# Indexer-key duplication moved from a PE matmul to Vector copies, with extra matmuls appended at the end of the PE stream

A Trainium2 kernel in raw Bass, reviewed for correctness before it was run.

## The reference

~~~python
import math
import jax
import jax.numpy as jnp
from jax import lax
import numpy as np
D_MODEL = 1024
BATCH = 1
SEQ = 256
DEPTH = 4
DEC_BATCH = 8
DEC_SEQ = 16
PAST_LEN = 128
CHUNK = 64
N_META = 16
N_MIXERS = 3
N_A = (DEPTH + N_MIXERS - 1) // N_MIXERS
N_B = (DEPTH + N_MIXERS - 2) // N_MIXERS
N_C = DEPTH // N_MIXERS
N_HEADS = 16
N_KV_HEADS = 4
HEAD_DIM = D_MODEL // N_HEADS
GROUP = N_HEADS // N_KV_HEADS
IDX_HEADS = 8
IDX_DIM = 64
TOP_K_MAX = 256
Q_BLOCK = 128
NEG_INF = -1e30
N_BUCKETS = 32
MAX_DISTANCE = 128
D_RNN = D_MODEL
LRU_BLOCKS = 4
LRU_BLOCK = D_RNN // LRU_BLOCKS
CONV_B = 4
LRU_C = 8.0
CONV_C = 3
D_FF = -(-8 * D_MODEL // (3 * 256)) * 256
RMS_EPS = 1e-6
kernel_name = "hybrid_dsa_rglru_shortconv_stream_step"
def rmsnorm(x, g):
    xf = x.astype(jnp.float32)
    y = xf * lax.rsqrt(jnp.mean(xf * xf, axis=-1, keepdims=True) + RMS_EPS)
    return (y * g.astype(jnp.float32)).astype(x.dtype)
def swiglu(x, w_gate, w_up, w_down):
    return (jax.nn.silu(x @ w_gate) * (x @ w_up)) @ w_down
def rel_bucket(rel):
    nb = N_BUCKETS // 2
    max_exact = nb // 2
    ret = jnp.where(rel > 0, nb, 0)
    n = jnp.abs(rel)
    nf = jnp.maximum(n, 1).astype(jnp.float32)
    large = max_exact + (jnp.log(nf / max_exact) / math.log(MAX_DISTANCE / max_exact)
                         * (nb - max_exact)).astype(jnp.int32)
    large = jnp.minimum(large, nb - 1)
    return ret + jnp.where(n < max_exact, n, large)
def causal_dwconv(x, buf, w):
    xe = jnp.concatenate([buf, x], axis=1)
    y = lax.conv_general_dilated(xe, w[:, None, :], window_strides=(1,), padding='VALID',
                                 dimension_numbers=('NWC', 'WIO', 'NWC'),
                                 feature_group_count=x.shape[-1])
    return y, xe[:, xe.shape[1] - (w.shape[0] - 1):]
def attend_block(qb, qib, wib, qp, qc, ks, vs, kis, k_pos, k_chunk, rel_table, n_sel):
    nq = qb.shape[0]
    s_idx = jnp.einsum('qhd,sd->qhs', qib, kis).astype(jnp.float32) * IDX_DIM ** -0.5
    score = jnp.einsum('qh,qhs->qs', wib.astype(jnp.float32), jax.nn.relu(s_idx))
    adm = k_chunk[None, :] <= qc[:, None]
    score = jnp.where(adm, score, -jnp.inf)
    _, idx = lax.top_k(score, n_sel)
    ok = jnp.take_along_axis(adm, idx, axis=1)
    kg = ks[idx]
    vg = vs[idx]
    qg = qb.reshape(nq, N_KV_HEADS, GROUP, HEAD_DIM)
    logits = jnp.einsum('qgrd,qkgd->qgrk', qg, kg).astype(jnp.float32) * HEAD_DIM ** -0.5
    bias = rel_table[rel_bucket(k_pos[idx] - qp[:, None])]
    logits = logits + bias.reshape(nq, n_sel, N_KV_HEADS, GROUP).transpose(0, 2, 3, 1).astype(jnp.float32)
    logits = jnp.where(ok[:, None, None, :], logits, NEG_INF)
    p = jax.nn.softmax(logits, axis=-1).astype(vg.dtype)
    return jnp.einsum('qgrk,qkgd->qgrd', p, vg).reshape(nq, N_HEADS * HEAD_DIM)
def mixer_a(xn, past_k, past_v, past_ki, q_pos, q_chunk, k_pos, k_chunk, n_sel,
            w_q, w_k, w_v, w_o, w_iq, w_ik, w_iw, rel_table):
    bn, t, _ = xn.shape
    q = (xn @ w_q).reshape(bn, t, N_HEADS, HEAD_DIM)
    k_new = (xn @ w_k).reshape(bn, t, N_KV_HEADS, HEAD_DIM)
    v_new = (xn @ w_v).reshape(bn, t, N_KV_HEADS, HEAD_DIM)
    qi = (xn @ w_iq).reshape(bn, t, IDX_HEADS, IDX_DIM)
    ki_new = xn @ w_ik
    wi = (xn @ w_iw) * IDX_HEADS ** -0.5
    if past_k is None:
        k_all, v_all, ki_all = k_new, v_new, ki_new
    else:
        k_all = jnp.concatenate([past_k, k_new], axis=1)
        v_all = jnp.concatenate([past_v, v_new], axis=1)
        ki_all = jnp.concatenate([past_ki, ki_new], axis=1)
    qblk = min(Q_BLOCK, t)
    nb = -(-t // qblk)
    pad = nb * qblk - t
    def to_blocks(a):
        a = jnp.pad(a, [(0, 0), (0, pad)] + [(0, 0)] * (a.ndim - 2))
        return a.reshape((bn, nb, qblk) + a.shape[2:])
    qpos_b = jnp.pad(q_pos, (0, pad), mode='edge').reshape(nb, qblk)
    qch_b = jnp.pad(q_chunk, (0, pad), mode='edge').reshape(nb, qblk)
    def per_seq(args):
        qs, qis, wis, ks, vs, kis = args
        return lax.map(lambda blk: attend_block(blk[0], blk[1], blk[2], blk[3], blk[4], ks, vs, kis,
                                                k_pos, k_chunk, rel_table, n_sel),
                       (qs, qis, wis, qpos_b, qch_b))
    o = lax.map(per_seq, (to_blocks(q), to_blocks(qi), to_blocks(wi), k_all, v_all, ki_all))
    o = o.reshape(bn, nb * qblk, N_HEADS * HEAD_DIM)[:, :t]
    return o @ w_o, k_new, v_new, ki_new
def lru_combine(left, right):
    a1, b1 = left
    a2, b2 = right
    return a1 * a2, a2 * b1 + b2
def mixer_b(xn, conv_buf, h0, w_y, b_y, w_x, b_x, conv_w, conv_b, w_r, b_r, w_i, b_i, lam, w_out, b_out):
    bn, t, _ = xn.shape
    y_branch = jax.nn.gelu(xn @ w_y + b_y)
    xb = xn @ w_x + b_x
    xc, new_buf = causal_dwconv(xb, conv_buf, conv_w)
    xc = xc + conv_b
    xblk = xc.reshape(bn, t, LRU_BLOCKS, LRU_BLOCK)
    r = jax.nn.sigmoid(jnp.einsum('btni,nij->btnj', xblk, w_r).reshape(bn, t, D_RNN) + b_r)
    ig = jax.nn.sigmoid(jnp.einsum('btni,nij->btnj', xblk, w_i).reshape(bn, t, D_RNN) + b_i)
    log_a = -LRU_C * r.astype(jnp.float32) * jax.nn.softplus(-lam.astype(jnp.float32))
    a = jnp.exp(log_a)
    u = jnp.sqrt(-jnp.expm1(2.0 * log_a)) * (ig * xc).astype(jnp.float32)
    u = u.at[:, 0].add(a[:, 0] * h0.astype(jnp.float32))
    _, h = lax.associative_scan(lru_combine, (a, u), axis=1)
    out = (h.astype(xn.dtype) * y_branch) @ w_out + b_out
    return out, h[:, -1].astype(xn.dtype), new_buf
def mixer_c(xn, conv_buf, w_in, conv_w, w_out):
    bg, cg, xx = jnp.split(xn @ w_in, 3, axis=-1)
    conv, new_buf = causal_dwconv(cg * xx, conv_buf, conv_w)
    return (bg * conv) @ w_out, new_buf
def trunk(x, past, q_pos, q_chunk, k_pos, k_chunk, n_sel, weights):
    (rel_bias, norm_mix, norm_ffn, norm_final,
     a_wq, a_wk, a_wv, a_wo, a_wiq, a_wik, a_wiw,
     b_wy, b_by, b_wx, b_bx, b_conv_w, b_conv_b, b_wr, b_br, b_wi, b_bi, b_lam, b_wo, b_bo,
     c_win, c_conv_w, c_wo, f_wg, f_wu, f_wd) = weights
    past_k, past_v, past_ki, past_h, past_cb, past_cc = past
    bn = x.shape[0]
    new_k, new_v, new_ki, new_h, new_cb, new_cc = [], [], [], [], [], []
    for l in range(DEPTH):
        s = l // N_MIXERS
        xn = rmsnorm(x, norm_mix[l])
        if l % N_MIXERS == 0:
            pk = None if past_k is None else past_k[s]
            pv = None if past_v is None else past_v[s]
            pki = None if past_ki is None else past_ki[s]
            out, kn, vn, kin = mixer_a(xn, pk, pv, pki, q_pos, q_chunk, k_pos, k_chunk, n_sel,
                                       a_wq[s], a_wk[s], a_wv[s], a_wo[s], a_wiq[s], a_wik[s], a_wiw[s],
                                       rel_bias)
            new_k.append(kn)
            new_v.append(vn)
            new_ki.append(kin)
        elif l % N_MIXERS == 1:
            h0 = jnp.zeros((bn, D_RNN), x.dtype) if past_h is None else past_h[s]
            cb = jnp.zeros((bn, CONV_B - 1, D_RNN), x.dtype) if past_cb is None else past_cb[s]
            out, hn, cbn = mixer_b(xn, cb, h0, b_wy[s], b_by[s], b_wx[s], b_bx[s], b_conv_w[s], b_conv_b[s],
                                   b_wr[s], b_br[s], b_wi[s], b_bi[s], b_lam[s], b_wo[s], b_bo[s])
            new_h.append(hn)
            new_cb.append(cbn)
        else:
            cc = jnp.zeros((bn, CONV_C - 1, D_MODEL), x.dtype) if past_cc is None else past_cc[s]
            out, ccn = mixer_c(xn, cc, c_win[s], c_conv_w[s], c_wo[s])
            new_cc.append(ccn)
        x = x + out
        x = x + swiglu(rmsnorm(x, norm_ffn[l]), f_wg[l], f_wu[l], f_wd[l])
    return (rmsnorm(x, norm_final), jnp.stack(new_k), jnp.stack(new_v), jnp.stack(new_ki),
            jnp.stack(new_h), jnp.stack(new_cb), jnp.stack(new_cc))
def setup_inputs(seed: int = 0) -> dict:
    key = jax.random.key(seed)
    ks = iter(jax.random.split(key, 48))
    def nrm(shape, scale=1.0):
        return jax.random.normal(next(ks), shape, jnp.float32) * scale
    def gain(shape):
        return 1.0 + nrm(shape, 0.02)
    d = D_MODEL
    u = jax.random.uniform(next(ks), (N_B, D_RNN), jnp.float32, minval=0.9, maxval=0.999)
    sa = u ** (1.0 / LRU_C)
    lam = jnp.log(sa) - jnp.log1p(-sa)
    return {
        "x_prompt": nrm((BATCH, SEQ, d)),
        "x_sample": nrm((DEC_BATCH, DEC_SEQ, d)),
        "cache_k": nrm((N_A, DEC_BATCH, PAST_LEN, N_KV_HEADS, HEAD_DIM)),
        "cache_v": nrm((N_A, DEC_BATCH, PAST_LEN, N_KV_HEADS, HEAD_DIM)),
        "cache_kidx": nrm((N_A, DEC_BATCH, PAST_LEN, IDX_DIM)),
        "state_h": nrm((N_B, DEC_BATCH, D_RNN), 0.5),
        "state_conv_b": nrm((N_B, DEC_BATCH, CONV_B - 1, D_RNN)),
        "state_conv_c": nrm((N_C, DEC_BATCH, CONV_C - 1, d)),
        "meta_tokens": nrm((N_META, d)),
        "rel_bias": nrm((N_BUCKETS, N_HEADS), 0.5),
        "norm_mix": gain((DEPTH, d)),
        "norm_ffn": gain((DEPTH, d)),
        "norm_final": gain((d,)),
        "a_wq": nrm((N_A, d, N_HEADS * HEAD_DIM), d ** -0.5),
        "a_wk": nrm((N_A, d, N_KV_HEADS * HEAD_DIM), d ** -0.5),
        "a_wv": nrm((N_A, d, N_KV_HEADS * HEAD_DIM), d ** -0.5),
        "a_wo": nrm((N_A, N_HEADS * HEAD_DIM, d), (N_HEADS * HEAD_DIM) ** -0.5),
        "a_wiq": nrm((N_A, d, IDX_HEADS * IDX_DIM), d ** -0.5),
        "a_wik": nrm((N_A, d, IDX_DIM), d ** -0.5),
        "a_wiw": nrm((N_A, d, IDX_HEADS), d ** -0.5),
        "b_wy": nrm((N_B, d, D_RNN), d ** -0.5),
        "b_by": nrm((N_B, D_RNN), 0.02),
        "b_wx": nrm((N_B, d, D_RNN), d ** -0.5),
        "b_bx": nrm((N_B, D_RNN), 0.02),
        "b_conv_w": nrm((N_B, CONV_B, D_RNN), CONV_B ** -0.5),
        "b_conv_b": nrm((N_B, D_RNN), 0.02),
        "b_wr": nrm((N_B, LRU_BLOCKS, LRU_BLOCK, LRU_BLOCK), LRU_BLOCK ** -0.5),
        "b_br": nrm((N_B, D_RNN), 0.02),
        "b_wi": nrm((N_B, LRU_BLOCKS, LRU_BLOCK, LRU_BLOCK), LRU_BLOCK ** -0.5),
        "b_bi": nrm((N_B, D_RNN), 0.02),
        "b_lam": lam,
        "b_wo": nrm((N_B, D_RNN, d), D_RNN ** -0.5),
        "b_bo": nrm((N_B, d), 0.02),
        "c_win": nrm((N_C, d, 3 * d), d ** -0.5),
        "c_conv_w": nrm((N_C, CONV_C, d), CONV_C ** -0.5),
        "c_wo": nrm((N_C, d, d), d ** -0.5),
        "f_wg": nrm((DEPTH, d, D_FF), d ** -0.5),
        "f_wu": nrm((DEPTH, d, D_FF), d ** -0.5),
        "f_wd": nrm((DEPTH, D_FF, d), D_FF ** -0.5),
    }
def reference(x_prompt, x_sample, cache_k, cache_v, cache_kidx, state_h, state_conv_b, state_conv_c,
              meta_tokens, rel_bias, norm_mix, norm_ffn, norm_final,
              a_wq, a_wk, a_wv, a_wo, a_wiq, a_wik, a_wiw,
              b_wy, b_by, b_wx, b_bx, b_conv_w, b_conv_b, b_wr, b_br, b_wi, b_bi, b_lam, b_wo, b_bo,
              c_win, c_conv_w, c_wo, f_wg, f_wu, f_wd):
    weights = (rel_bias, norm_mix, norm_ffn, norm_final,
               a_wq, a_wk, a_wv, a_wo, a_wiq, a_wik, a_wiw,
               b_wy, b_by, b_wx, b_bx, b_conv_w, b_conv_b, b_wr, b_br, b_wi, b_bi, b_lam, b_wo, b_bo,
               c_win, c_conv_w, c_wo, f_wg, f_wu, f_wd)
    bp, seq, _ = x_prompt.shape
    pos_p = jnp.arange(N_META + seq, dtype=jnp.int32)
    chunk_p = jnp.where(pos_p < N_META, -1, (pos_p - N_META) // CHUNK)
    meta = jnp.broadcast_to(meta_tokens.astype(x_prompt.dtype)[None], (bp, N_META, D_MODEL))
    xp = jnp.concatenate([meta, x_prompt], axis=1)
    yp, k_p, v_p, ki_p, h_p, cb_p, cc_p = trunk(xp, (None, None, None, None, None, None),
                                                pos_p, chunk_p, pos_p, chunk_p,
                                                min(TOP_K_MAX, seq // 4), weights)
    y_prompt = yp[:, N_META:]
    past_len = cache_k.shape[2]
    dec_seq = x_sample.shape[1]
    k_pos_s = jnp.arange(past_len + dec_seq, dtype=jnp.int32)
    k_chunk_s = k_pos_s // CHUNK
    q_pos_s = past_len + jnp.arange(dec_seq, dtype=jnp.int32)
    q_chunk_s = q_pos_s // CHUNK
    y_sample, k_s, v_s, ki_s, h_s, cb_s, cc_s = trunk(
        x_sample, (cache_k, cache_v, cache_kidx, state_h, state_conv_b, state_conv_c),
        q_pos_s, q_chunk_s, k_pos_s, k_chunk_s, min(TOP_K_MAX, (past_len + dec_seq) // 4), weights)
    return (y_prompt, y_sample, k_p, v_p, ki_p, h_p, cb_p, cc_p, k_s, v_s, ki_s, h_s, cb_s, cc_s)
_drawn_inputs = setup_inputs
def setup_inputs(seed=0):
    import zlib
    import numpy as np
    out = dict(_drawn_inputs(seed))
    spreads = {}
    factors = {'norm_final': 2.728, 'b_by': 2.94, 'b_br': 6.708, 'b_bi': 6.093}
    for name, (base, spread) in spreads.items():
        noise = np.random.default_rng([zlib.crc32(name.encode()), seed]).standard_normal(out[name].shape)
        drawn = base * np.exp(spread * noise) if base else spread * noise
        out[name] = jnp.asarray(drawn.astype(out[name].dtype))
    for name, factor in factors.items():
        out[name] = (out[name] * factor).astype(out[name].dtype)
    return out
~~~

## The kernel before

This version passed the check below.

Parts that the change does not touch are left out, as marked.

~~~python
from contextlib import ExitStack
import numpy as np
import concourse.bass as bass
from concourse import mybir
F32 = mybir.dt.float32
F32R = mybir.dt.float32r
BF16 = mybir.dt.bfloat16
ALU = mybir.AluOpType
ACT = mybir.ActivationFunctionType
D = 1024
CH = D // 128
META, SEQ = 16, 256
NP_TOK = META + SEQ
NB, NQ, PAST = 8, 16, 128
T = NP_TOK + NB * NQ
S0 = NP_TOK
DEPTH, FF = 4, 2816
FCH = FF // 128
HEADS, KVH, HD = 16, 4, 64
IH = 8
CHUNK = 64
EPS = 1e-6
KEYS_S = PAST + NQ
KEYS_A = META + 2 * CHUNK
KEYS_B = NP_TOK
TOPK_P, TOPK_S = 64, 36
ROUNDS_P = TOPK_P // 8
PAD_S = -TOPK_S % 8
ROUNDS_S = (TOPK_S + PAD_S) // 8
REL = NP_TOK - 1
RELW = REL + 128
TAKEN, INADM, DUMMY = -2.0 ** 127, -2.0 ** 126, 2.0 ** 126
MASKED = -1e30
RING = 4
AHEAD = 3
U_ATTN, U_REC, U_CONV, U_FFN = 25, 28, 32, 44 + 24
MIX = [U_ATTN, U_REC, U_CONV, U_ATTN]
UNIT0 = [sum(MIX[:l]) + l * U_FFN for l in range(DEPTH)]
NU = UNIT0[3] + MIX[3] + U_FFN
T_ATTN, T_REC, T_CONV, T_FFN = 33, 8 + 8 + 8, 24 + 8, 44 + 8
MIXT = [T_ATTN, T_REC, T_CONV, T_ATTN]
TILE0 = [sum(MIXT[:l]) + l * T_FFN for l in range(DEPTH)]
REC = [("x", 0), ("x", 1), ("x", 2), ("x", 3), ("x", 4), ("x", 5), ("g", 0), ("x", 6), ("x", 7), ("g", 1),
# ... lines 44 to 47 left out
WARM_UP, TAIL_BUSY = 17, 5
(P_NMIX, P_NFFN, P_NFIN, P_BY, P_BX, P_CW, P_CB, P_BR, P_BI, P_LAM, P_BO, P_CC) = (
    0, 4, 8, 9, 10, 11, 15, 16, 17, 18, 19, 20)
NPAR = 23
C_ID, C_DUP, C_D16, C_BSEL = 0, 128, 256, 272
NCONST = 280
BUCKET_FROM = [0, 1, 2, 3, 4, 5, 6, 7, 8, 12, 16, 23, 32, 46, 64, 91]
# ... lines 55 to 62 left out
XC_P, XC_S = 3 + NP_TOK, 3 + NQ
XCW = XC_P + NB * XC_S
CC_P, CC_S = 2 + NP_TOK, 2 + NQ
CCW = CC_P + NB * CC_S
LAYER_OF_A = [0, 3]
U_WO, U_WO_R = 17, 20
# ... lines 69 to 78 left out
GROUPS = [core_groups(a) for a in range(2)]
ITEMS = [[it for g in GROUPS[a] for it in g] for a in range(2)]
N_IT = [len(i) for i in ITEMS]
IB = [0, N_IT[0]]
GROUP_OF = [[g for g, its in enumerate(GROUPS[a]) for _ in its] for a in range(2)]
LAST = [[max(n for n, h in enumerate(GROUP_OF[a]) if h == g) for g in range(len(GROUPS[a]))] for a in range(2)]
GB = [0, len(GROUPS[0])]
PROMPT = [[n for n, it in enumerate(ITEMS[a]) if it[0] == "prompt"] for a in range(2)]
PB = [0, len(PROMPT[0])]
# ... lines 88 to 101 left out
USE, N_USE = zip(*[turn_uses(a) for a in range(2)])
UB = [0, N_USE[0]]
# ... lines 104 to 110 left out
FB = [0, fours(0, len(GROUPS[0]))]
SLOT_COL = (0, 256, 128, 384)
def samples(a, g):
    return sum(its[0][0] == 'sample' for its in GROUPS[a][:g])
SB = [0, samples(0, len(GROUPS[0]))]
# ... lines 116 to 129 left out
OUT, N_OUT = zip(*[out_groups(a) for a in range(2)])
OB = [0, N_OUT[0]]
LAG_NORM, LAG_TURN, LAG_COPY, LAG_PV, LAG_HI, LAG_LO = 1, 3, 4, 5, 6, 7
WO_TAIL = 9
Q_LATE = 8
# ... lines 135 to 144 left out
DENSE = [dense_steps(a) for a in range(2)]
OPENING = (11, 18, 20, 22)
def step_of(a, k, b):
    return next(n for n, blocks in enumerate(DENSE[a]) if (k, b) in blocks)
def program(nc, w_all, x_t, params, consts, rel_t, st_b, st_h, st_c, ck_t, cki_t, cv,
            y_t, k_t, v_t, ki_t, h_o, cb_o, cc_o):
    ctx = ExitStack()
    with ctx:
# ... lines 153 to 171 left out
        def sem(name):
            return ctx.enter_context(nc.semaphore(name))
# ... lines 174 to 214 left out
        R = Region(rh, hbytes)
# ... lines 216 to 229 left out
        R = Region(rb, buf_bytes)
# ... lines 231 to 234 left out
        NR = 4
# ... lines 236 to 244 left out
        R = Region(rtemp, 4 * T * 4)
        NL = 5
# ... lines 247 to 252 left out
        R = Region(rh, hbytes)
# ... lines 254 to 262 left out
        R = Region(rh, hbytes)
# ... lines 264 to 268 left out
        bank = [ctx.enter_context(nc.psum_tensor(f"bank{n}", [128, 512], F32)) for n in range(8)]
        scratch = nc.dram_tensor("rel_scratch", (HEADS, RELW), F32, kind="Internal").ap()
# ... lines 271 to 360 left out
        FED = []
# ... lines 362 to 376 left out
        OUTS = [6, 6 + 2, 6 + 2 + 1, 6 + 2 + 1 + 6]
# ... lines 378 to 439 left out
        def _(pool):
# ... lines 441 to 448 left out
            def load_core(a):
                pool.dma_start(bias_p[:], bass.AP(scratch.tensor, offset=RELW - 1 - (REL - META - 128) - (NP_TOK - 1),
                                                  ap=[[1, 128], [RELW, HEADS], [1, NP_TOK]])).then_inc(in_bias, 16)
                for pr in range(2):
                    pool.dma_start(bias_s[:, pr, :], bass.AP(scratch.tensor, offset=8 * pr * RELW + RELW - 1 - (REL - PAST) - (KEYS_S - 1),
                                   ap=[[RELW, 8], [1, NQ], [1, KEYS_S]])).then_inc(in_bias, 16)
                    pool.dma_start(bias_m[:, pr, :], bass.AP(scratch.tensor, offset=8 * pr * RELW + RELW - 1 - REL - (META - 1),
                                   ap=[[RELW, 8], [1, NQ], [1, META]])).then_inc(in_bias, 16)
                pool.dma_start(v_c[:], cv[a]).then_inc(in_bias, 16)
            def load_keys(a):
                pool.dma_start(ki_s[0:64, :, 0:PAST], cki_t[a]).then_inc(in_cache, 16)
                pool.dma_start(ki_s[64:128, :, 0:PAST], cki_t[a]).then_inc(in_cache, 16)
                for pr in range(2):
                    pool.dma_start(k_s[:, :, pr, 0:PAST], ck_t[a][:, pr]).then_inc(in_cache, 16)
            def squares(n, m, tile):
                if tile is not None:
# ... lines 465 to 505 left out
            def recurrent(l):
# ... lines 507 to 536 left out
                for what in (restart, scale, merge):
                    for m in range(4, CH):
                        what(m)
                pool.tensor_copy(h_last, qq[:, :, S0 - 1:T:NQ].rearrange("p c e -> p e c")).then_inc(hist, 1)
                pool.wait_ge(hist, 2)
                pool.dma_start(cb_o, hist_b[:]).then_inc(out_sem, 16)
# ... lines 543 to 560 left out
            for l in range(DEPTH):
                if l in LAYER_OF_A:
# ... lines 563 to 571 left out
                    pool.wait_ge(aux_ready, 3 * a + 1)
                    pool.dma_start(ki_t[a], kiw[0:64, :]).then_inc(out_sem, 16)
                    pool.wait_ge(evacuated, TILE0[l] + 9)
                    for gi in range(2):
                        rows = slice(64 * gi, 64 * gi + 64)
                        pool.dma_start(k_t[a][rows, :, 0:NP_TOK], kz[rows, gi, :, :]).then_inc(out_sem, 16)
                    for pr in range(2):
                        pool.dma_start(k_t[a][:, pr, NP_TOK:T].rearrange("p (b q) -> p b q", b=NB),
                                       k_s[:, :, pr, PAST:KEYS_S]).then_inc(out_sem, 16)
                    pool.dma_start(v_t[a], v_f[:]).then_inc(out_sem, 16)
                    rows_of_core(a)
# ... lines 583 to 596 left out
        def _(pe):
            def unit(i, u, k, blocks, rhs, c0, ps, first, last, fed_from=None, cols=128, done=True, half=None, after=None):
                s = u % RING
                if i is None and u == 0:
# ... lines 601 to 605 left out
                for n, (b, kc) in enumerate(blocks):
                    if i is None and u == 0 and b == 4:
                        pe.wait_ge(lo_ready, 1)
                    if fed_from is not None:
                        pe.wait_ge(fed, fed_from + kc + 1)
                    wh, wl = (w[:, s, b * 128:b * 128 + cols] for w in (w_hi, w_lo))
                    pe.matmul(out, wh, hi[:, kc, c0:T], start=(first and n == 0), stop=False)
                    pe.matmul(out, wh, lo[:, kc, c0:T], start=False, stop=False)
# ... lines 614 to 624 left out
            def sum_squares(n):
                if n == 0:
                    pe.wait_ge(part_sq, CH - 1)
                else:
                    pe.wait_ge(acc_ready, acc_count(n + 1, 0))
                pe.matmul(bank[4][:, 0:T], ones[:], sqsum[:], start=True, stop=True).then_inc(ss_done, 1)
            def project(l, u0, t0, n4, rhs, c0, fed_from, norm=None):
                if norm is not None:
                    for j in range(4):
                        bank_free(None, 0, t0 + j)
                        unit(None, u0 + j, 0, full, rhs, c0, bank[(t0 + j) % 4], True, True, fed_from if j == 0 else None,
                             after=lambda n, j=j: sum_squares(norm) if j == 1 and n == 4 else None)
                    u0, t0, n4, fed_from = u0 + 4, t0 + 4, n4 - 1, None
                with pe.Fori(0, n4) as i:
                    for j in range(4):
                        bank_free(i, 4, t0 + j)
                        unit(i, u0 + j, 4, full, rhs, c0, bank[(t0 + j) % 4], True, True,
                             fed_from if j == 0 else None)
            def ffn(l):
                u0, t0 = UNIT0[l] + MIX[l], TILE0[l] + MIXT[l]
                project(l, u0, t0, 44 // 4, (a_hi, a_lo), C0[l], FED[l]["ffn"], 2 * l + 1)
                u0, t0 = u0 + 44, t0 + 44
                with pe.Fori(0, 2) as i:
                    for j in range(4):
                        bank_free(i, 4, t0 + j)
                        for w in range(3):
                            blocks = [(b, 8 * w + b) for b in range(8) if 8 * w + b < FCH]
                            unit(i, u0 + 3 * j + w, 12, blocks, (h_hi, h_lo), C0[l], bank[(t0 + j) % 4],
                                 w == 0, w == 2, FED[l]["hid"] if j == 0 else None)
            def attention(l, a):
                u0, t0 = UNIT0[l], TILE0[l]
                inp = (a_hi, a_lo)
                f = FED[l]["in"]
                c0 = C0[l]
                def proj(j, cols=128, c0=0, after=None):
                    bank_free(None, 0, t0 + j)
                    unit(None, u0 + j, 0, full, inp, c0, bank[(t0 + j) % 4], True, True,
                         f if j == 0 else None, cols, after=after)
                proj(0, 72)
                if a:
                    sum_squares(2 * l)
                proj(1)
                proj(2, after=lambda n: sum_squares(2 * l) if not a and n == 2 else None)
                if not a:
                    proj(3)
                pe.wait_ge(evacuated, t0 + 1)
                pe.wait_ge(rstd_ready, 2 * l + 1)
                if a == 0:
                    pe.wait_ge(in_small, 64)
                pe.matmul(bank[4][:, 0:T], cst[0:64, C_DUP:C_DUP + 128], kiw[0:64, :], start=True, stop=True)
                for n, c in enumerate((META, META + 128, S0)):
                    mm = pe.transpose(bank[5][:, 8 * n:8 * n + 8], kiw[64:72, c:c + 128], cst[64:72, C_ID + 64:C_ID + 72])
                mm.then_inc(aux_done, 1)
                proj(3 if a else 4)
                pe.wait_ge(aux_ready, 3 * a + 2)
                pe.matmul(bank[5][:, 64:72], w_exp[:], cst[:, C_BSEL:C_BSEL + 8], start=True, stop=True).then_inc(aux_done, 1)
                if a:
                    proj(4)
                def score_bank(r):
                    r += 20 * a
                    if r >= 2:
                        pe.wait_ge(relu_done, r - 1)
                    return bank[6 + r % 2]
                def score(k):
                    if k < 0:
                        return
                    if k < 4:
                        pe.wait_ge(evacuated, t0 + 2 + k)
                        ps = score_bank(k)
                        pe.matmul(ps[:, 0:2 * KEYS_A], qi_t[:, k, 0:128], kiz[:, :, 0:KEYS_A],
                                  start=True, stop=True).then_inc(sc_done, 1)
                    elif k < 12:
                        ps, h = score_bank(k), k - 4
                        pe.matmul(ps[:, 0:KEYS_B], qi_t[:, h // 2, 128:256], kiz[:, h % 2, :],
                                  start=True, stop=True).then_inc(sc_done, 1)
                    elif k % 2 == 0 and k < 28:
                        b = (k - 12) // 2
                        if b == 0:
                            pe.wait_ge(in_cache, 64 * (a + 1))
                            pe.wait_ge(scores_copied, a)
                        ps = score_bank(12 + b)
                        pe.matmul(ps[:, 0:KEYS_S], qi_blk[:, b, :], ki_s[:, b, :], start=True, stop=True).then_inc(sc_done, 1)
                    elif k % 2 and 15 <= k < 31:
                        b = (k - 15) // 2
                        if b == 0:
                            pe.wait_ge(aux_ready, 3 * a + 3)
                        pe.wait_ge(relu_done, 20 * a + 12 + b + 1)
                        pe.matmul(bank[4][:, 0:KEYS_S], w_blk[:, b, :], relu_s[b % 2][:], start=(b == 0),
                                  stop=(b == NB - 1)).then_inc(wsum_done, 1)
                def values_by_token():
# ... lines 715 to 734 left out
                def dense(k, b):
# ... lines 736 to 748 left out
                    out = dense_bank(a, j - 13)[:, 0:T - c0]
                    wh, wl = (w[:, u % RING, 128 * b:128 * b + 128] for w in (w_hi, w_lo))
                    pe.matmul(out, wh, hi[:, kc, c0:T], start=(kc == ends[0]), stop=False)
                    pe.matmul(out, wh, lo[:, kc, c0:T], start=False, stop=False)
# ... lines 753 to 757 left out
                def logits(n):
# ... lines 759 to 765 left out
                    if kind == "prompt":
                        t, gi, r = what
                        pe.wait_ge(evacuated, t0 + 9 + 4 * gp + r + 1)
                        mm = pe.matmul(ps, q_t[:, 4 * gp + r, 128 * t:128 * t + 128], kz[:, gi, gp, 0:keys], start=True, stop=True)
                    elif kind == "sample":
                        b = what
                        pe.wait_ge(masks, 3 * a + 3)
                        pe.wait_ge(evacuated, t0 + 9 + 4 * gp + 4)
                        pe.matmul(ps, sel_b[:, b, :], mask[2][:, 0:KEYS_S], start=True, stop=False)
                        mm = pe.matmul(ps, q_blk[:, gp, b, :], k_s[:, b, gp, :], start=False, stop=True)
                    else:
# ... lines 777 to 798 left out
                def values(g):
# ... lines 800 to 819 left out
                    elif kind == "sample":
# ... lines 821 to 824 left out
                        pe.wait_ge(few_spread, SB[a] + samples(a, g) + 1)
                        mm = pe.matmul(ps[:], v_tok[:, 2 + what // 4, 128 * gp:128 * gp + 128], few_t[:], start=False, stop=True)
                    else:
                        mm = pe.matmul(ps[:, 0:128], v_meta[0:META, 0, 128 * gp:128 * gp + 128], p[0:META, 0, 0:128],
                                       start=True, stop=True)
                    mm.then_inc(pv_done, 1)
                for n in range(N_IT[a] + LAG_PV + 1):
# ... lines 832 to 842 left out
                for m in range(8):
                    j, u = 25 + m, u0 + 21 + m // 2
                    pe.wait_ge(evacuated, t0 + (j - 1 if m < 2 else j - 3))
                    unit(None, u, 0, [(4 * (m % 2) + b, 4 + b) for b in range(4)], (b_hi, b_lo), c0, bank[(t0 + j) % 4],
                         True, True, done=(m % 2 == 1), half=(first_done if m % 2 == 0 else None))
            def recurrent(l):
                u0, t0, f = UNIT0[l], TILE0[l], FED[l]
                for k, (kind, m) in enumerate(REC):
                    if kind == "g":
# ... lines 852 to 854 left out
                        for g in range(4):
                            if m:
                                pe.wait_ge(gate_out, 4 * m - 3 + g)
                            unit(None, u0 + k, 0, [(2 * g, 2 * m), (2 * g + 1, 2 * m + 1)], (b_hi, b_lo), 0, bank[4 + g],
                                 True, True, done=(g == 3))
                        continue
                    tile = t0 + rec_unit(kind, m)[1]
                    bank_free(None, 0, tile)
                    unit(None, u0 + k, 0, full, (a_hi, a_lo), 0, bank[tile % 4], True, True, f["in"] if k == 0 else None)
                    if k == 0:
                        sum_squares(2 * l)
                for part in range(2):
                    for m in range(CH):
                        if part == 0 and m == 0:
                            pe.wait_ge(gate_out, 4 * 4)
                        if part == 0 and m >= 4:
                            pe.wait_ge(evacuated, t0 + 9 + m)
                        unit(None, u0 + 20 + 4 * part + m // 2, 0, [(4 * (m % 2) + b, 4 * part + b) for b in range(4)],
                             (b_hi, b_lo), 0, out_bank(t0, m), part == 0, part == 1, f["hy"] if m == 0 else None,
                             done=(m % 2 == 1), half=(first_done if part and m % 2 == 0 else None))
            def conv(l):
                u0, t0, f = UNIT0[l], TILE0[l], FED[l]
                project(l, u0, t0, 6, (a_hi, a_lo), 0, f["in"], 2 * l)
                project(l, u0 + 24, t0 + 24, 2, (b_hi, b_lo), 0, f["v"])
            pe.wait_ge(pool_set, 1)
            for _ in range(WARM_UP):
                pe.matmul(bank[7][:, 0:128], ones[:], ones[:], start=True, stop=True)
            attention(0, 0)
            ffn(0)
            recurrent(1)
            ffn(1)
            conv(2)
            ffn(2)
            attention(3, 1)
            ffn(3)
            pe.wait_ge(acc_ready, acc_count(8, CH - 1))
            for _ in range(TAIL_BUSY):
                pe.matmul(bank[7][:, 0:128], ones[:], ones[:], start=True, stop=True)
            pe.wait_ge(last_sq, 1)
            for c in range(3):
                for n, v in enumerate((sqsum, gate_s)):
                    mm = pe.matmul(bank[4][:, 8 * c:8 * c + 8], v[:, META + 128 * c:META + 128 * c + 128], ones[:, 0:8],
                                   start=(n == 0), stop=(n == 1))
            mm.then_inc(ss_done, 1)
            for _ in range(TAIL_BUSY):
                pe.matmul(bank[7][:, 0:128], ones[:], ones[:], start=True, stop=True)
            pe.wait_ge(last_sq, 2)
            pe.matmul(bank[5][:, 0:T - META], ones[:], up_s[:, 0:T - META], start=True, stop=True).then_inc(rows_out, 1)
        @block.scalar
        def _(act):
            act.dma_start(x[:, 0, :], x_t[:, 0, :]).then_inc(in_x[0], 16)
            act.dma_start(x[:, 1, :], x_t[:, 1, :]).then_inc(in_second, 16)
            act.dma_start(x[:, 4:6, :], x_t[:, 4:6, :]).then_inc(in_x[2], 16)
            def split(i, k, u):
                if i is None and u >= NU:
                    return
                s = u % RING
                if u >= RING:
                    act.wait_ge(unit_used, aff(i, k, u - RING + 1))
                act.wait_ge(raw_in[s], aff(i, 4 * k, 16 * (u // RING + 1)))
                nc.scalar.activation(w_hi[:, s, :], raw[:, s, :], ACT.Copy).then_inc(hi_ready, 1)
            def normed(n, m, tile, dst, g):
                if tile is not None:
                    act.wait_ge(evacuated, tile + 1)
                nc.scalar.activation(dst[:, m, :], x[:, m, :], ACT.Copy, scale=par[:, g, m:m + 1]).then_inc(xhi, 1)
            tables = [-1]
            def table(func):
                tables[0] += 1
                nc.scalar.activation(warm[:, tables[0]:tables[0] + 1], ones[:, 0:1], func)
            def rms(n):
                if n == 0:
                    act.wait_ge(pool_set, 2)
                act.wait_ge(ss_done, n + 1)
                nc.scalar.activation(std[:], bank[4][:, 0:T], ACT.Sqrt, bias=eps_c[:], scale=1.0 / D).then_inc(std_ready, 1)
            def residual(l, u_end, tile, dst, g):
                table(ACT.Sqrt)
                for m in range(CH):
                    for u in range(u_end[m][0], u_end[m][1]):
                        split(None, 0, u + AHEAD)
                    if dst is not None:
                        normed(None, m, tile + m, dst, g)
                    elif g == P_NFIN:
                        act.wait_ge(evacuated, tile + m + 1)
                        nc.scalar.activation(yg[:, m, :], x[:, m, :], ACT.Copy, scale=par[:, g, m:m + 1]).then_inc(gained, 1)
            def residual_pairs(u, tile, dst, g):
                table(ACT.Sqrt)
                for m in range(0, CH, 2):
                    split(None, 0, u + m // 2 + AHEAD)
# ... lines 943 to 946 left out
            def ffn(l):
# ... lines 948 to 951 left out
                with act.Fori(0, FCH // 2) as i:
                    for j in range(2):
# ... lines 954 to 957 left out
                        act.wait_ge(hid_ready, aff(i, 2, FCH * l + j + 1))
                        dst = h_hi[:, bass.ds(i * 2 + j, 1), c0:T].rearrange("p o t -> p (o t)")
                        nc.scalar.activation(dst, hid_s[:, c0:T], ACT.Copy).then_inc(hid_hi, 1)
                u0, t0 = u0 + 44, t0 + 44
                residual(l, [(u0 + 3 * m, u0 + 3 * m + 3) for m in range(CH)], t0,
                         a_hi if l < DEPTH - 1 else None, P_NMIX + l + 1 if l < DEPTH - 1 else P_NFIN)
            def attention(l, a):
# ... lines 965 to 969 left out
                def relu(r):
# ... lines 971 to 978 left out
                    else:
                        b = 8 * a + r - 12
                        if b >= 2:
                            act.wait_ge(wsum_done, b - 1)
                        keys = KEYS_S
                        dst = relu_s[b % 2][:]
                    nc.scalar.activation(dst, src[:, 0:keys], ACT.Relu).then_inc(relu_done, 1)
# ... lines 986 to 1019 left out
                def values_of_meta():
                    act.wait_ge(vt_ready, a + 1)
                    for s in range(4):
                        ins = nc.scalar.activation(v_meta[:, s, :], bank[6][:, 0:256], ACT.Copy,
                                                   scale=cst[:, C_BSEL + 2 * s:C_BSEL + 2 * s + 1])
                    ins.then_inc(v_meta_ready, 1)
                def high(g):
                    act.wait_ge(pv_done, GB[a] + g + 1)
                    if g < 2:
                        act.wait_ge(out_sem, 16 * OUTS[l])
                    for src, dst in out_views(a, g, b_hi):
                        ins = nc.scalar.activation(dst, src, ACT.Copy)
                    ins.then_inc(o_hi, 1)
                start = [step_of(a, k, 0) for k in range(8)]
                for n in range(N_IT[a] + LAG_HI):
# ... lines 1035 to 1115 left out
            act.wait_ge(raw_in[0], 16)
            nc.scalar.activation(w_hi[:, 0, 0:512], raw[:, 0, 0:512], ACT.Copy).then_inc(first_hi, 1)
            act.wait_ge(in_second, 16)
            normed(None, 1, None, a_hi, P_NMIX)
            nc.scalar.activation(w_hi[:, 0, 512:1024], raw[:, 0, 512:1024], ACT.Copy).then_inc(hi_ready, 1)
            for m in range(2, CH):
                if m % 2 == 0:
# ... lines 1123 to 1142 left out
        def _(dve):
            steps = [0]
            def chain(ins):
                steps[0] += 1
                ins.then_inc(step, 1)
                dve.wait_ge(step, steps[0])
            def split(i, k, u):
                if i is None and u >= NU:
                    return
                s = u % RING
                dve.wait_ge(hi_ready, aff(i, k, u + 1))
                nc.vector.tensor_tensor(w_lo[:, s, :], raw[:, s, :], w_hi[:, s, :].bitcast(F32), ALU.subtract).then_inc(lo_ready, 1)
            nhi = [0]
            def normed(m, src_hi, dst, g):
# ... lines 1157 to 1194 left out
            def ffn(l):
                u0, t0, c0 = UNIT0[l] + MIX[l], TILE0[l] + MIXT[l], C0[l]
                rms(2 * l + 1)
                with dve.Fori(0, FCH // 2) as i:
                    for j in range(2):
# ... lines 1200 to 1204 left out
                        scaled(up_s[:, c0:T], bank[(t0 + 2 * j + 1) % 4], c0).then_inc(evacuated, 1)
                        dve.wait_ge(evacuated, aff(i, 4, t0 + 2 * j + 2))
                        dve.wait_ge(silu_ready, aff(i, 2, FCH * l + j + 1))
                        dve.wait_ge(fed, aff(i, 2, FED[l]["hid"] + j))
                        nc.vector.tensor_tensor(hid_s[:, c0:T], silu_s[:, c0:T], up_s[:, c0:T], ALU.mult).then_inc(hid_ready, 1)
                        dve.wait_ge(hid_hi, aff(i, 2, FCH * l + j + 1))
                        m = bass.ds(i * 2 + j, 1)
                        one = lambda h: h[:, m, c0:T].rearrange("p o t -> p (o t)")
                        nc.vector.tensor_tensor(one(h_lo), hid_s[:, c0:T], one(h_hi).bitcast(F32), ALU.subtract).then_inc(fed, 1)
                u0, t0 = u0 + 44, t0 + 44
                residual(l, [(u0 + 3 * m, u0 + 3 * m + 3) for m in range(CH)], t0, c0,
                         (a_hi, a_lo) if l < DEPTH - 1 else None, P_NMIX + l + 1)
            def attention(l, a):
                u0, t0 = UNIT0[l], TILE0[l]
                c0 = C0[l]
                rows = [slice(0, 64), slice(64, 128)]
                streams = lambda v: v.rearrange("p (b q) -> p b q", b=NB)
                def tile(j):
                    split(None, 0, u0 + j + AHEAD)
                    return done(j)
                def done(j):
                    dve.wait_ge(unit_used, u0 + j + 1)
                    return bank[(t0 + j) % 4]
                ps = tile(0)
                rms(2 * l)
                scaled(kiw[0:72, :], ps, rows=72).then_inc(evacuated, 1)
                def indexer_q(j):
                    ps = tile(1 + j)
                    if j == 0:
                        dve.wait_ge(zeroed, ZEROED * a + 3)
                    nc.vector.tensor_tensor(qi_t[:, j, :], ps[:, META:S0], rstd[:, META:S0], ALU.mult)
                    for par_, p in enumerate(rows):
                        c = 64 * par_ + NQ * j
                        ins = nc.vector.tensor_tensor(qi_blk[p, :, c:c + NQ], streams(ps[p, S0:T]), streams(rstd[p, S0:T]), ALU.mult)
                    ins.then_inc(evacuated, 1)
                indexer_q(0)
                dve.wait_ge(aux_done, 2 * a + 1)
                chain(nc.vector.tensor_scalar(w_tok[:].rearrange("p t h -> p (t h)"), bank[5][:, 0:24], float(np.float32(IH ** -0.5)), None, ALU.mult))
                for par_, p in enumerate(rows):
                    ins = nc.vector.tensor_copy(kiz[p, par_, :], bank[4][p, 0:NP_TOK])
                ins.then_inc(aux_ready, 1)
                for par_ in range(2):
                    ins = nc.vector.tensor_tensor(
                        w_exp[:, 64 * par_:64 * par_ + 64].rearrange("p (h q) -> p h q", h=4),
                        cst[:, C_D16:C_D16 + 16].rearrange("p (o q) -> p o q", o=1).to_broadcast([128, 4, 16]),
                        w_tok[:, 2, par_:8:2].rearrange("p (h o) -> p h o", o=1).to_broadcast([128, 4, 16]), ALU.mult)
                ins.then_inc(aux_ready, 1)
                nc.vector.tensor_copy(ki_s[:, :, PAST:KEYS_S], streams(bank[4][:, S0:T])).then_inc(step, 1)
                steps[0] += 1
                indexer_q(1)
                if a == 0:
                    indexer_q(2)
                dve.wait_ge(aux_done, 2 * a + 2)
                diag = bass.AP(w_blk[:].tensor, offset=w_blk[:].offset, ap=[list(w_blk[:].ap[0]), [128 + NQ, NB], [1, NQ]])
                nc.vector.tensor_tensor(
                    diag, cst[:, C_D16:C_D16 + 16].rearrange("p (o q) -> p o q", o=1).to_broadcast([128, NB, NQ]),
                    bank[5][:, 64:72].rearrange("p (b o) -> p b o", o=1).to_broadcast([128, NB, NQ]), ALU.mult).then_inc(aux_ready, 1)
                if a:
                    indexer_q(2)
                indexer_q(3)
                def sums(r):
                    s = 12 * a + r
                    dve.wait_ge(relu_done, 20 * a + r + 1)
                    t, heads = (0, (2 * r, 2 * r + 1)) if r < 4 else (1, (r - 4,))
                    keys = (KEYS_A, KEYS_B)[t]
                    w = work[t][:, 0:keys]
                    for n, h in enumerate(heads):
                        src = relu_p[s % NR][:, keys * n:keys * n + keys]
                        if h == 0:
                            ins = nc.vector.tensor_scalar(w, src, w_tok[:, t, 0:1], None, ALU.mult)
                        else:
                            ins = nc.vector.scalar_tensor_tensor(out=w, in0=src, scalar=w_tok[:, t, h:h + 1], in1=w,
                                                                 op0=ALU.mult, op1=ALU.add)
                        if n < len(heads) - 1:
                            chain(ins)
                    ins.then_inc(summed, 1)
                    dve.wait_ge(summed, s + 1)
                def admitted(t):
                    c = META + CHUNK * (2 * t + 1)
                    chain(nc.vector.memset(work[t][0:64, c:c + CHUNK], INADM))
                def take(t):
                    chain(nc.vector.max(top8[:, t, :], work[t][:]))
                    chain(nc.vector.match_replace(work[t][:], top8[:, t, :], work[t][:], TAKEN))
                def mask_made(t):
                    nc.vector.tensor_scalar(mask[t][:], work[t][:], TAKEN, MASKED, ALU.not_equal, ALU.mult).then_inc(masks, 1)
                def keys_out(k):
                    ps = done(5 + k)
                    if k == 0:
                        dve.wait_ge(zeroed, ZEROED * a + 4)
                    if k < 2:
                        for gi, p in enumerate(rows):
                            nc.vector.tensor_tensor(kz[p, gi, k, :], ps[p, 0:S0], rstd[p, 0:S0], ALU.mult)
                        nc.vector.tensor_tensor(k_s[:, :, k, PAST:KEYS_S], streams(ps[:, S0:T]), streams(rstd[:, S0:T]),
                                                ALU.mult).then_inc(evacuated, 1)
                    else:
# ... lines 1300 to 1302 left out
                def queries_out(m, ps):
                    if m == 0:
                        dve.wait_ge(zeroed, ZEROED * a + 5)
                    gp, r = m // 4, m % 4
                    queries(q_t[:, m, :], ps[:, META - c0:S0 - c0], rstd[:, META:S0])
                    for gi, p in enumerate(rows):
                        c = 64 * gi + NQ * r
                        if not c0:
                            queries(q_blk[p, gp, NB, c:c + NQ], ps[p, 0:META], rstd[p, 0:META])
                        ins = queries(q_blk[p, gp, 0:NB, c:c + NQ], streams(ps[p, S0 - c0:T - c0]), streams(rstd[p, S0:T]))
                    ins.then_inc(evacuated, 1)
                def values_out():
                    dve.wait_ge(vt_done, a + 1)
# ... lines 1316 to 1318 left out
                def few_out(g):
# ... lines 1320 to 1324 left out
                    for s in range(4):
                        rows = slice(32 * s, 32 * s + 32)
                        ins = nc.vector.tensor_copy(few_t[rows, SLOT_COL[s]:SLOT_COL[s] + 128], turned[rows, :])
                    ins.then_inc(few_spread, 1)
                def spread():
                    dve.wait_ge(evacuated, t0 + 9)
                    nc.vector.tensor_copy(v_p[:, :, 4:12, 0:NQ], v_f[:, :, S0:T].rearrange("p c (b q) -> p c b q", b=NB)).then_inc(v_spread, 1)
                    nc.vector.tensor_copy(v_p[:, :, 0:4, 0:META], v_f[:, :, 0:META].rearrange("p c (o q) -> p c o q", o=1)
                                          .to_broadcast([128, 2, 4, META])).then_inc(v_spread, 1)
# ... lines 1334 to 1365 left out
                chain(nc.vector.memset(work[2][:, KEYS_S:KEYS_S + PAD_S], DUMMY))
                nc.vector.tensor_copy(work[2][:, 0:KEYS_S], bank[4][:, 0:KEYS_S]).then_inc(scores_copied, 1)
                queries_out(1, done(10))
                split(None, 0, u0 + 11 + AHEAD)
# ... lines 1370 to 1403 left out
                def low(g):
                    dve.wait_ge(o_hi, OB[a] + OUT[a][g][0] + 1)
                    for (src, dst), (_, hi) in zip(out_views(a, g, b_lo), out_views(a, g, b_hi)):
                        ins = nc.vector.tensor_tensor(dst, src, hi.bitcast(F32), ALU.subtract)
                    ins.then_inc(o_ready, 1)
                def half_out(m):
                    if m % 2:
# ... lines 1411 to 1522 left out
            def conv(l):
# ... lines 1524 to 1529 left out
                for m in range(CH):
# ... lines 1531 to 1536 left out
                    dve.wait_ge(evacuated, t0 + 3 * m + 2)
                    nc.vector.tensor_tensor(ce[:, m, 2:CC_P], gate_s[:, 0:S0], up_s[:, 0:S0], ALU.mult).then_inc(conv_ready, 1)
                    nc.vector.tensor_tensor(rows(ce[:, m, CC_P:CCW])[:, :, 2:CC_S], rows(gate_s[:, S0:T]), rows(up_s[:, S0:T]),
                                            ALU.mult).then_inc(conv_ready, 1)
# ... lines 1541 to 1558 left out
            def constants():
# ... lines 1560 to 1567 left out
                nc.vector.tensor_copy(
                    sel_b[:].rearrange("p b (r q) -> p b r q", r=8),
                    bass.AP(cst[:].tensor, offset=cst[:, C_ID:C_ID + 128].offset,
                            ap=[list(cst[:].ap[0]), [NQ, NB], [0, 8], [1, NQ]])).then_inc(consts_made, 1)
            def softplus():
                s = lambda k: small[:, k, :]
# ... lines 1574 to 1591 left out
            dve.wait_ge(first_hi, 1)
            nc.vector.tensor_tensor(w_lo[:, 0, 0:512], raw[:, 0, 0:512], w_hi[:, 0, 0:512].bitcast(F32), ALU.subtract).then_inc(first_lo, 1)
            dve.wait_ge(in_second, 16)
            normed(1, a_hi, a_lo, P_NMIX)
# ... lines 1596 to 1635 left out
HEAD_OF = [8 * (j // 4) + j % 4 + 4 * half for j in range(CH) for half in range(2)]
# ... lines 1637 to 1666 left out
def kernel(**inputs):
# ... lines 1668 to 1700 left out
    args = {k: nc.dram_tensor(f"in_{k}", v.shape, mybir.dt.from_np(v.dtype), kind="ExternalInput").ap() for k, v in ins.items()}
    args |= {k: nc.dram_tensor(f"out_{k}", s, F32, kind="ExternalOutput").ap() for k, s in outs.items()}
# ... lines 1703 to 1718 left out
~~~

## The change

The indexer keys in `kiw[0:64, :]` are needed on both partition halves of `kiz` and `ki_s`. Instead of multiplying by the `C_DUP` matrix into `bank[4]` and evacuating the result, the Vector engine now copies them straight from `kiw`, writing to partitions 64 to 127 as well. This removes one wide fp32 matmul from each attention layer. At the end of the PE stream, a series of matmuls of several widths and column offsets into the idle `bank[6]` lets their durations be compared in a trace.

~~~diff
--- before.py
+++ after.py
@@ -670,9 +670,8 @@
                 pe.wait_ge(evacuated, t0 + 1)
                 pe.wait_ge(rstd_ready, 2 * l + 1)
                 if a == 0:
                     pe.wait_ge(in_small, 64)
-                pe.matmul(bank[4][:, 0:T], cst[0:64, C_DUP:C_DUP + 128], kiw[0:64, :], start=True, stop=True)
                 for n, c in enumerate((META, META + 128, S0)):
                     mm = pe.transpose(bank[5][:, 8 * n:8 * n + 8], kiw[64:72, c:c + 128], cst[64:72, C_ID + 64:C_ID + 72])
                 mm.then_inc(aux_done, 1)
                 proj(3 if a else 4)
@@ -899,8 +898,14 @@
             for _ in range(TAIL_BUSY):
                 pe.matmul(bank[7][:, 0:128], ones[:], ones[:], start=True, stop=True)
             pe.wait_ge(last_sq, 2)
             pe.matmul(bank[5][:, 0:T - META], ones[:], up_s[:, 0:T - META], start=True, stop=True).then_inc(rows_out, 1)
+            spare = h_hi[:].rearrange("p c t -> p (c t)")
+            for n, c, times in ((512, 0, 4), (256, 0, 4), (400, 0, 4), (400, 4, 3), (400, 8, 3), (400, 16, 3), (400, 32, 3)):
+                for _ in range(times):
+                    pe.matmul(bank[6][:, 0:n], w_hi[:, 0, 0:128], spare[:, c:c + n], start=True, stop=True)
+            for _ in range(3):
+                pe.matmul(bank[6][:, 0:400], ident_b[:], sel_b[:].rearrange("p b r -> p (b r)")[:, 0:400], start=True, stop=True)
         @block.scalar
         def _(act):
             act.dma_start(x[:, 0, :], x_t[:, 0, :]).then_inc(in_x[0], 16)
             act.dma_start(x[:, 1, :], x_t[:, 1, :]).then_inc(in_second, 16)
@@ -1240,17 +1245,18 @@
                 indexer_q(0)
                 dve.wait_ge(aux_done, 2 * a + 1)
                 chain(nc.vector.tensor_scalar(w_tok[:].rearrange("p t h -> p (t h)"), bank[5][:, 0:24], float(np.float32(IH ** -0.5)), None, ALU.mult))
                 for par_, p in enumerate(rows):
-                    ins = nc.vector.tensor_copy(kiz[p, par_, :], bank[4][p, 0:NP_TOK])
+                    ins = nc.vector.tensor_copy(kiz[p, par_, :], kiw[0:64, 0:NP_TOK])
                 ins.then_inc(aux_ready, 1)
                 for par_ in range(2):
                     ins = nc.vector.tensor_tensor(
                         w_exp[:, 64 * par_:64 * par_ + 64].rearrange("p (h q) -> p h q", h=4),
                         cst[:, C_D16:C_D16 + 16].rearrange("p (o q) -> p o q", o=1).to_broadcast([128, 4, 16]),
                         w_tok[:, 2, par_:8:2].rearrange("p (h o) -> p h o", o=1).to_broadcast([128, 4, 16]), ALU.mult)
                 ins.then_inc(aux_ready, 1)
-                nc.vector.tensor_copy(ki_s[:, :, PAST:KEYS_S], streams(bank[4][:, S0:T])).then_inc(step, 1)
+                nc.vector.tensor_copy(ki_s[0:64, :, PAST:KEYS_S], streams(kiw[0:64, S0:T]))
+                nc.vector.tensor_copy(ki_s[64:128, :, PAST:KEYS_S], streams(kiw[0:64, S0:T])).then_inc(step, 1)
                 steps[0] += 1
                 indexer_q(1)
                 if a == 0:
                     indexer_q(2)
~~~

## The check

The check is the build for the chip, then a run in the instruction-level simulator with its race detector on. The run must end, and the outputs must be finite and agree with the reference within bounds. The ways it can end:

A. it passes
B. a data race: two accesses to the same memory (SBUF, PSUM or DRAM) that nothing orders, a PSUM bank conflict among them
C. a semaphore race: a wait that different increments can meet, or an increment or clear that is not ordered with a wait and can change what the wait sees
D. deadlock or hang: instructions wait on each other for ever, whether the build finds the cycle, the simulator stops, or the run times out
E. NaN or inf turns up in an output or on the way
F. wrong values: finite, but they differ from the reference by more than the check allows
G. a read of memory that was never written or still holds another tile's data, or an access out of bounds
H. the build refuses the kernel: no space, an operand or instruction that the hardware rules do not allow, or a check of the builder such as low-precision accumulation
I. the chip stops the program with an error

## The review, before the run

**Read of `kiw` after its own write on DVE.** `scaled(kiw[0:72, :], ps, rows=72).then_inc(evacuated, 1)` is a DVE write, and DVE now reads it back. The Trainium skill's "VectorE: DVE Perf Modes" page says program order alone does not make this safe. A cross-engine chain closes it. PE runs `pe.wait_ge(evacuated, t0 + 1)`, then the transposes, then `mm.then_inc(aux_done, 1)`. DVE runs `dve.wait_ge(aux_done, 2 * a + 1)` before the first new copy. The increment sits on the last transpose, so the count of `aux_done` is unchanged at two per layer.

**Partition shift.** `kiz[p, par_, :]` with `p = 64:128` takes `kiw[0:64, 0:NP_TOK]`. There is one SBUF input, starting at 0, and the output starts at 64 with 64 partitions. The quadrant hazard concerns two SBUF inputs, so it does not apply. Shapes are [64, 272] on both sides. For `ki_s` they are [64, 8, 16] on both sides, and the two copies cover all 128 partitions that the old single copy covered.

**Publication of `ki_s`.** Only the second copy carries `.then_inc(step, 1)`, and `steps[0]` still rises by one, so later `chain` waits match. PE reads `ki_s` only from score step 12 on. By then it has waited on `evacuated` up to `t0 + 5`, which later DVE instructions raise. Letting the last instruction of a run signal for the earlier ones is already the pattern in `indexer_q` and `keys_out`.

**Reuse of `kiw`.** DVE now reads it slightly later than `aux_ready` 3a+1. The Pool DMA to `ki_t` only reads it. If `kiw` shares bytes with `b_hi`, `high` waits for `out_sem` at `16 * OUTS[l]`. For layer 0 that is six DMAs, the later ones issued after `evacuated` reaches `TILE0[l] + 9`, well past the `ki_s` copies. ACT's waits on `pv_done` also follow this DVE work.

**`bank[4]`.** The sum of squares is still read before `rstd_ready`, for which PE still waits. The next writer is the weighted sum, behind `relu_done` and `aux_ready`. No reader of the duplicated keys in `bank[4]` remains in the shown code: `kiz` and `ki_s` were its two uses.

**Values.** The duplication was a product with ones, so a copy gives the same numbers, or closer ones. Top-k selection should not move.

**Tail, PSUM.** The widest product is 512 fp32 columns, exactly one bank. `bank[6]` was last used in attention, and PE has since waited on ACT and DVE results through `ffn(3)`. The final sums use banks 4 and 5. Nothing reads the new contents, and `TAIL_BUSY` already treats `bank[7]` the same way.

**Tail, operands.** NU is 382, so the last unit in slot 0 is 380. PE has already consumed it, and `split` returns at `u >= NU`. `w_hi` with `h_hi` is the pair the FFN already multiplies. `ident_b` and `sel_b` are constants that must survive from layer 0 to layer 3; the matching dtype is inferred.

**Least trusted place.** `spare` covers columns 0 to 511 of `h_hi` flattened with T = 400: all of chunk 0 and 112 columns of chunk 1. If `C0[3]` is 16, layer 3 writes only `c0:T`, so columns 0 to 15 and 400 to 415 keep bytes from an attention buffer sharing the region, or from an earlier FFN. Earlier FFNs with `c0` = 0 wrote them, so they are not virgin memory. Their writers precede many PE waits. Old masks or marks of -2^127 are finite, and the products go nowhere. The other exposure is a final output buffer placed in that region outside the lines shown. `yg` cannot overlap those chunks, because it is written while PE still reads every chunk of `h_hi`.

**Hang.** No wait is added and no increment is lost. The tail matmuls wait for nothing.

A 0.86, B 0.04, C 0.01, D 0.01, E 0.02, F 0.02, G 0.02, H 0.02, I 0.00

Forecast: A.

## The result

The version read memory that it had not written, or went out of bounds.

~~~text
RuntimeError: Attempt to read data for sbuf tensor h_hi_90 (id: 47) accessed memory that's potentially conflicting with
  - q_t_97 (line 156, 
~~~

## The repair

A later version passed the same check. Against the failing version:

~~~diff
--- before.py
+++ after.py
@@ -893,19 +893,19 @@
             for c in range(3):
                 for n, v in enumerate((sqsum, gate_s)):
                     mm = pe.matmul(bank[4][:, 8 * c:8 * c + 8], v[:, META + 128 * c:META + 128 * c + 128], ones[:, 0:8],
                                    start=(n == 0), stop=(n == 1))
             mm.then_inc(ss_done, 1)
             for _ in range(TAIL_BUSY):
                 pe.matmul(bank[7][:, 0:128], ones[:], ones[:], start=True, stop=True)
             pe.wait_ge(last_sq, 2)
             pe.matmul(bank[5][:, 0:T - META], ones[:], up_s[:, 0:T - META], start=True, stop=True).then_inc(rows_out, 1)
-            spare = h_hi[:].rearrange("p c t -> p (c t)")
+            spare = w_lo[:].rearrange("p s n -> p (s n)")
             for n, c, times in ((512, 0, 4), (256, 0, 4), (400, 0, 4), (400, 4, 3), (400, 8, 3), (400, 16, 3), (400, 32, 3)):
                 for _ in range(times):
                     pe.matmul(bank[6][:, 0:n], w_hi[:, 0, 0:128], spare[:, c:c + n], start=True, stop=True)
             for _ in range(3):
                 pe.matmul(bank[6][:, 0:400], ident_b[:], sel_b[:].rearrange("p b r -> p (b r)")[:, 0:400], start=True, stop=True)
         @block.scalar
         def _(act):
             act.dma_start(x[:, 0, :], x_t[:, 0, :]).then_inc(in_x[0], 16)
             act.dma_start(x[:, 1, :], x_t[:, 1, :]).then_inc(in_second, 16)
~~~

## Why

**The fault.** `spare = h_hi[:].rearrange("p c t -> p (c t)")` flattens the whole of `h_hi`, and the new loop multiplies `spare[:, c:c + n]` for seven width and offset pairs. These reads ignore the column start `c0`, which every other printed access to `h_hi` and `h_lo` respects.

In `ffn`, ACT writes `h_hi[:, bass.ds(i * 2 + j, 1), c0:T]`. PE later reads `hi[:, kc, c0:T]`. By these lines the first `c0` columns of each chunk are not written by the last FFN if `C0[3]` is above zero. The definition of `C0` is left out. The `if not c0` branch in `queries_out`, and a tail that works on `T - META` columns, point to `C0[3]` being META, 16.

`R = Region(rh, hbytes)` appears three times, so several sets of tensors are laid over the same bytes. The tool names `h_hi_90` and `q_t_97`. Attention in layer 3 fills `q_t` by `queries(q_t[:, m, :], ...)`, and `ffn(3)` then takes back only `c0:T` of each chunk. Whatever `q_t` filled of the rest still belongs to it.

With T = 400, and assuming rows of T columns, the flattened columns 0–15 and 400–415 are stale within the first 512:

- 512 wide from 0 reads both ranges.
- 256 wide from 0 and 400 wide from 0 read 0–15.
- 400 wide from 4 reads 4–403, and from 8 reads 8–407, so each touches both ranges.
- 400 wide from 16 reads 16–415, and from 32 reads 32–431, so each touches 400–415.

On these numbers every pair touches stale columns, and the first range, 0–511, contains all the others, so the first of the new matmuls would already be refused. Chunks 0 and 1 were otherwise fully written by `ffn(3)`, and the down projection had already read them. On the same assumptions the unwritten leading columns are the only part of `spare[:, 0:512]` that can still belong to `q_t`.

**The repair.** The only changed line makes `spare` a view of `w_lo`. The highest column read is still 511. Slot 0 of `w_lo` is at least 1024 columns wide, since eight blocks of 128 are taken from it. DVE writes the slot whole by `nc.vector.tensor_tensor(w_lo[:, s, :], raw[:, s, :], w_hi[:, s, :].bitcast(F32), ALU.subtract)`. The last unit in slot 0 is 380 of NU = 382, PE used it earlier in its own stream, and `split` returns for `u >= NU`. The bytes are written, settled and not rewritten. This cures the read rather than silencing the check.

The removal of the `C_DUP` matmul, the new `kiz` and `ki_s` copies, and the `ident_b` and `sel_b` products are identical in the version that passed. They have nothing to do with the fault.

**Not settled.** The message is cut after `line 156,`. It shows neither the instruction, the columns nor any further conflicting tensors. The value of `C0[3]`, the place of `q_t` within the region and the row length of `h_hi` are in lines left out.

## On a chip

Probably only the checker objects. The stale bytes would be multiplied into `bank[6]` at the end of the PE stream, and no shown line reads that result. This rests on the code shown; no chip run is shown.

## The review in hindsight

The review found the cause and chose another letter. It wrote that "columns 0 to 15 and 400 to 415 keep bytes from an attention buffer sharing the region, or from an earlier FFN". It then closed the suspicion with "they are not virgin memory" and "the products go nowhere".

That step judged the read by its effect on the outputs. The simulator judges ownership: a read through `h_hi` of bytes last written through `q_t` is refused, however finite the bytes and however unused the product. "Earlier FFNs with `c0` = 0 wrote them" gave no cover either, because the attention of layer 3 comes after those FFNs and before `ffn(3)`.

The sentence "`w_hi` with `h_hi` is the pair the FFN already multiplies" is true of the pair, but the FFN multiplies it only over `c0:T`. Setting `hi[:, kc, c0:T]` in `unit` beside `spare[:, c:c + n]`, together with the repeated `R = Region(rh, hbytes)`, pointed to the gap before any run, although the value of `C0[3]` had to be inferred. The work on `kiw`, `kiz` and `ki_s` was borne out: that code passed unchanged.

## What to carry to other kernels

When an instruction borrows a buffer merely as filler, compare its read range with the range last written through that same tensor, including the leading columns that a column offset skips. In a region shared by several tensors, earlier complete writes do not help once another tensor has been written over the bytes. A matmul's read of bytes last written through another tensor fails the check even if its result is discarded, so for a filler buffer check that the range read was last written whole through that tensor, that the reader has waited for that write, and that nothing writes those bytes later without being ordered after the read.
